# Packed weight stream split into one DRAM input per matrix, with a rewritten sync-engine load schedule and the partial-run switch removed

A Trainium2 kernel in raw Bass, reviewed for correctness before it was run.

## The reference

~~~python
import jax
import jax.numpy as jnp
from jax import lax
import numpy as np
D_MODEL = 2048
BATCH = 1
SEQ = 512
DEPTH = 1
DEC_BATCH = 8
DEC_SEQ = 1
PAST_LEN = 4096
PAGE_SIZE = 128
N_GROUPS = 4
G_WIDTH = D_MODEL // N_GROUPS
A_CONV = 3
RET_HEADS = 4
RET_DK = G_WIDTH // RET_HEADS
RET_DV = G_WIDTH // RET_HEADS
RET_CHUNK = 128
ROPE_BASE = 10000.0
RWKV_HEAD = 64
RWKV_HEADS = G_WIDTH // RWKV_HEAD
W_LORA = 64
A_LORA = 64
G_LORA = 128
SHIFT_W = 3 * G_WIDTH + W_LORA + A_LORA + G_LORA
RWKV_GN_EPS = 64e-5
D_CONV = 31
N_MEM = 256
XA_HEADS = 4
XA_HD = D_MODEL // XA_HEADS
D_FF = 4 * D_MODEL
A_COLS = 3 * G_WIDTH
B_COLS = 4 * G_WIDTH
C_COLS = SHIFT_W
D_COLS = 2 * G_WIDTH
P_IN = A_COLS + B_COLS + C_COLS + D_COLS
EPS = 1e-6
kernel_name = 'hybrid_parallel_groups_decoder_step'
def rmsnorm(x, g):
    xf = x.astype(jnp.float32)
    y = xf * lax.rsqrt(jnp.mean(xf * xf, axis=-1, keepdims=True) + EPS)
    return (y * g.astype(jnp.float32)).astype(x.dtype)
def layernorm_lastdim(x, eps):
    xf = x.astype(jnp.float32)
    mu = jnp.mean(xf, axis=-1, keepdims=True)
    var = jnp.mean(jnp.square(xf - mu), axis=-1, keepdims=True)
    return (xf - mu) * lax.rsqrt(var + eps)
def causal_dwconv(x_ext, w):
    return lax.conv_general_dilated(x_ext, w[:, None, :].astype(x_ext.dtype), window_strides=(1,), padding='VALID', dimension_numbers=('NWC', 'WIO', 'NWC'), feature_group_count=x_ext.shape[-1])
def rotary(x, pos):
    d = x.shape[-1]
    inv = ROPE_BASE ** (-jnp.arange(0, d, 2, dtype=jnp.float32) / d)
    ang = pos.astype(jnp.float32)[:, None] * inv[None, :]
    cos = jnp.cos(ang)[None, :, None, :]
    sin = jnp.sin(ang)[None, :, None, :]
    x1, x2 = jnp.split(x.astype(jnp.float32), 2, axis=-1)
    return jnp.concatenate([x1 * cos - x2 * sin, x2 * cos + x1 * sin], axis=-1)
def retention_log_decay():
    return jnp.log1p(-jnp.exp2(-5.0 - jnp.arange(RET_HEADS, dtype=jnp.float32)))
def retention_chunk(S, qkv, lg):
    q, k, v = qkv
    L = q.shape[1]
    idx = jnp.arange(L, dtype=jnp.float32)
    diff = idx[:, None] - idx[None, :]
    dmat = jnp.where(diff[None] >= 0, jnp.exp(lg[:, None, None] * jnp.maximum(diff, 0.0)[None]), 0.0)
    scores = jnp.einsum('bihd,bjhd->bhij', q, k) * dmat[None]
    inner = jnp.einsum('bhij,bjhe->bihe', scores, v)
    q_dec = jnp.exp(lg[None, :] * (idx[:, None] + 1.0))
    cross = jnp.einsum('bihd,bhde->bihe', q, S) * q_dec[None, :, :, None]
    k_dec = jnp.exp(lg[None, :] * (L - 1.0 - idx[:, None]))
    S_new = jnp.exp(lg * L)[None, :, None, None] * S + jnp.einsum('bjhd,bjhe->bhde', k * k_dec[None, :, :, None], v)
    return S_new, inner + cross
def retention(q, k, v, S0):
    B, L, H, _ = q.shape
    C = RET_CHUNK if L % RET_CHUNK == 0 else L
    n = L // C
    def to_chunks(t):
        return t.reshape(B, n, C, H, t.shape[-1]).swapaxes(0, 1)
    lg = retention_log_decay()
    S, out = lax.scan(lambda S, c: retention_chunk(S, c, lg), S0, (to_chunks(q), to_chunks(k), to_chunks(v)))
    return out.swapaxes(0, 1).reshape(B, L, H, -1), S
def wkv7_scan(S0, r, w, k, v, kk, a):
    def step(S, inp):
        r_t, w_t, k_t, v_t, kk_t, a_t = inp
        sa = jnp.einsum('bhij,bhj->bhi', S, -kk_t)
        S = S * w_t[:, :, None, :] + sa[..., None] * (kk_t * a_t)[:, :, None, :] + v_t[..., None] * k_t[:, :, None, :]
        return S, jnp.einsum('bhij,bhj->bhi', S, r_t)
    def tm(t):
        return jnp.moveaxis(t, 1, 0)
    S, out = lax.scan(step, S0, (tm(r), tm(w), tm(k), tm(v), tm(kk), tm(a)))
    return jnp.moveaxis(out, 0, 1), S
def token_mixers(h, st, p, pos0):
    st_a, st_ret, st_shift, st_wkv, st_d = st
    B, L, _ = h.shape
    f32 = jnp.float32
    dt = h.dtype
    proj = h @ p['w_in']
    pa, pb, pc, pd = jnp.split(proj, [A_COLS, A_COLS + B_COLS, A_COLS + B_COLS + C_COLS], axis=-1)
    a_b, a_c, a_h = jnp.split(pa, 3, axis=-1)
    u = a_c * a_h
    u_ext = jnp.concatenate([st_a.astype(u.dtype), u], axis=1)
    y_a = a_b * causal_dwconv(u_ext, p['conv_a_w'])
    new_a = u_ext[:, -(A_CONV - 1):]
    q, k, v, g = jnp.split(pb, 4, axis=-1)
    pos = pos0 + jnp.arange(L)
    q = rotary(q.reshape(B, L, RET_HEADS, RET_DK), pos)
    k = rotary(k.reshape(B, L, RET_HEADS, RET_DK), pos) * (RET_DK ** -0.5)
    v = v.reshape(B, L, RET_HEADS, RET_DV).astype(f32)
    o_b, new_ret = retention(q, k, v, st_ret.astype(f32))
    y_b = jax.nn.silu(g.astype(f32)) * layernorm_lastdim(o_b, EPS).reshape(B, L, G_WIDTH)
    prev = jnp.concatenate([st_shift[:, None, :].astype(pc.dtype), pc[:, :-1]], axis=1)
    xs = pc + (prev - pc) * p['mu_c']
    new_shift = pc[:, -1]
    r, kc, vc, wl, al, gl = jnp.split(xs, [G_WIDTH, 2 * G_WIDTH, 3 * G_WIDTH, 3 * G_WIDTH + W_LORA, 3 * G_WIDTH + W_LORA + A_LORA], axis=-1)
    w = -jax.nn.softplus(-(p['w0'] + jnp.tanh(wl) @ p['w2'])) - 0.5
    decay = jnp.exp(-jnp.exp(w.astype(f32)))
    a = jax.nn.sigmoid((p['a0'] + al @ p['a2']).astype(f32))
    gate = (jax.nn.sigmoid(gl) @ p['g2']).astype(f32)
    def hs(t):
        return t.astype(f32).reshape(B, L, RWKV_HEADS, RWKV_HEAD)
    kk = hs(kc * p['k_k'])
    kk = kk / jnp.maximum(jnp.sqrt(jnp.sum(kk * kk, axis=-1, keepdims=True)), 1e-12)
    a4 = hs(a)
    k4 = hs(kc.astype(f32) * (1.0 + (a - 1.0) * p['k_a'].astype(f32)))
    r4 = hs(r)
    v4 = hs(vc)
    o_c, new_wkv = wkv7_scan(st_wkv.astype(f32), r4, hs(decay), k4, v4, kk, a4)
    o_c = layernorm_lastdim(o_c, RWKV_GN_EPS).reshape(B, L, G_WIDTH) * p['lnx_g'].astype(f32) + p['lnx_b'].astype(f32)
    bonus = jnp.sum(r4 * k4 * p['r_k'].astype(f32).reshape(RWKV_HEADS, RWKV_HEAD), axis=-1, keepdims=True) * v4
    y_c = (o_c + bonus.reshape(B, L, G_WIDTH)) * gate
    d1, d2 = jnp.split(pd, 2, axis=-1)
    u_d = d1 * jax.nn.sigmoid(d2)
    ud_ext = jnp.concatenate([st_d.astype(u_d.dtype), u_d], axis=1)
    c = causal_dwconv(ud_ext, p['conv_d_w']) + p['conv_d_b']
    c = layernorm_lastdim(c, EPS) * p['ln_d_g'].astype(f32) + p['ln_d_b'].astype(f32)
    y_d = jax.nn.silu(c)
    new_d = ud_ext[:, -(D_CONV - 1):]
    y = jnp.concatenate([y_a.astype(dt), y_b.astype(dt), y_c.astype(dt), y_d.astype(dt)], axis=-1) @ p['w_out']
    new_st = (new_a.astype(st_a.dtype), new_ret.astype(st_ret.dtype), new_shift.astype(st_shift.dtype), new_wkv.astype(st_wkv.dtype), new_d.astype(st_d.dtype))
    return y, new_st
def memory_kv(mem, p):
    B, M, _ = mem.shape
    mn = rmsnorm(mem, p['g_mem'])
    mk = (mn @ p['wk_x']).reshape(B, M, XA_HEADS, XA_HD)
    mv = (mn @ p['wv_x']).reshape(B, M, XA_HEADS, XA_HD)
    return mk, mv
def cross_attention(h, mk, mv, p):
    B, L, _ = h.shape
    q = (h @ p['wq_x']).reshape(B, L, XA_HEADS, XA_HD)
    s = jnp.einsum('blhd,bmhd->bhlm', q.astype(jnp.float32), mk.astype(jnp.float32)) * (XA_HD ** -0.5)
    pr = jax.nn.softmax(s, axis=-1)
    o = jnp.einsum('bhlm,bmhd->blhd', pr, mv.astype(jnp.float32)).reshape(B, L, D_MODEL)
    return o.astype(h.dtype) @ p['wo_x']
def trunk_layer(x, mk, mv, st, p, pos0):
    y, new_st = token_mixers(rmsnorm(x, p['g_mix']), st, p, pos0)
    x = x + y
    x = x + cross_attention(rmsnorm(x, p['g_xa']), mk, mv, p)
    hm = rmsnorm(x, p['g_mlp'])
    x = x + jnp.square(jax.nn.relu(hm @ p['w_up'])) @ p['w_down']
    return x, new_st
def setup_inputs(seed: int = 0) -> dict:
    key = jax.random.key(seed)
    ks = iter(jax.random.split(key, 48))
    def nrm(shape, scale):
        return jax.random.normal(next(ks), shape, jnp.float32) * scale
    def unif(shape, lo, hi):
        return lo + (hi - lo) * jax.random.uniform(next(ks), shape, jnp.float32)
    G = G_WIDTH
    return {
        'x_prompt': nrm((BATCH, SEQ, D_MODEL), 1.0),
        'x_sample': nrm((DEC_BATCH, DEC_SEQ, D_MODEL), 1.0),
        'mem_prompt': nrm((BATCH, N_MEM, D_MODEL), 1.0),
        'state_conv_a': nrm((DEPTH, DEC_BATCH, A_CONV - 1, G), 1.0),
        'state_ret': nrm((DEPTH, DEC_BATCH, RET_HEADS, RET_DK, RET_DV), 1.0),
        'state_shift': nrm((DEPTH, DEC_BATCH, SHIFT_W), 1.0),
        'state_wkv': nrm((DEPTH, DEC_BATCH, RWKV_HEADS, RWKV_HEAD, RWKV_HEAD), 0.5),
        'state_conv_d': nrm((DEPTH, DEC_BATCH, D_CONV - 1, G), 1.0),
        'cache_mem_k': nrm((DEPTH, DEC_BATCH, N_MEM, XA_HEADS, XA_HD), 1.0),
        'cache_mem_v': nrm((DEPTH, DEC_BATCH, N_MEM, XA_HEADS, XA_HD), 1.0),
        'g_mix': 1.0 + nrm((DEPTH, D_MODEL), 0.02),
        'w_in': nrm((DEPTH, D_MODEL, P_IN), D_MODEL ** -0.5),
        'conv_a_w': nrm((DEPTH, A_CONV, G), A_CONV ** -0.5),
        'mu_c': unif((DEPTH, SHIFT_W), 0.0, 1.0),
        'w0': unif((DEPTH, G), -6.0, -1.0),
        'w2': nrm((DEPTH, W_LORA, G), 0.5 * W_LORA ** -0.5),
        'a0': nrm((DEPTH, G), 0.1),
        'a2': nrm((DEPTH, A_LORA, G), A_LORA ** -0.5),
        'g2': nrm((DEPTH, G_LORA, G), G_LORA ** -0.5),
        'k_k': 1.0 + nrm((DEPTH, G), 0.1),
        'k_a': 1.0 + nrm((DEPTH, G), 0.1),
        'r_k': nrm((DEPTH, G), 0.1),
        'lnx_g': 1.0 + nrm((DEPTH, G), 0.02),
        'lnx_b': nrm((DEPTH, G), 0.02),
        'conv_d_w': nrm((DEPTH, D_CONV, G), D_CONV ** -0.5),
        'conv_d_b': nrm((DEPTH, G), 0.02),
        'ln_d_g': 1.0 + nrm((DEPTH, G), 0.02),
        'ln_d_b': nrm((DEPTH, G), 0.02),
        'w_out': nrm((DEPTH, D_MODEL, D_MODEL), D_MODEL ** -0.5),
        'g_xa': 1.0 + nrm((DEPTH, D_MODEL), 0.02),
        'g_mem': 1.0 + nrm((DEPTH, D_MODEL), 0.02),
        'wq_x': nrm((DEPTH, D_MODEL, D_MODEL), D_MODEL ** -0.5),
        'wk_x': nrm((DEPTH, D_MODEL, D_MODEL), D_MODEL ** -0.5),
        'wv_x': nrm((DEPTH, D_MODEL, D_MODEL), D_MODEL ** -0.5),
        'wo_x': nrm((DEPTH, D_MODEL, D_MODEL), D_MODEL ** -0.5),
        'g_mlp': 1.0 + nrm((DEPTH, D_MODEL), 0.02),
        'w_up': nrm((DEPTH, D_MODEL, D_FF), D_MODEL ** -0.5),
        'w_down': nrm((DEPTH, D_FF, D_MODEL), D_FF ** -0.5),
        'g_final': 1.0 + nrm((D_MODEL,), 0.02),
    }
def reference(x_prompt, x_sample, mem_prompt, state_conv_a, state_ret, state_shift, state_wkv, state_conv_d, cache_mem_k, cache_mem_v, g_mix, w_in, conv_a_w, mu_c, w0, w2, a0, a2, g2, k_k, k_a, r_k, lnx_g, lnx_b, conv_d_w, conv_d_b, ln_d_g, ln_d_b, w_out, g_xa, g_mem, wq_x, wk_x, wv_x, wo_x, g_mlp, w_up, w_down, g_final):
    xp = x_prompt
    xs = x_sample
    Bp = x_prompt.shape[0]
    dt = x_prompt.dtype
    conv_a_p, conv_a_s, ret_p, ret_s, shift_p, shift_s = [], [], [], [], [], []
    wkv_p, wkv_s, conv_d_p, conv_d_s, mem_k_p, mem_v_p = [], [], [], [], [], []
    for l in range(DEPTH):
        p = {'g_mix': g_mix[l], 'w_in': w_in[l], 'conv_a_w': conv_a_w[l], 'mu_c': mu_c[l], 'w0': w0[l], 'w2': w2[l], 'a0': a0[l], 'a2': a2[l], 'g2': g2[l], 'k_k': k_k[l], 'k_a': k_a[l], 'r_k': r_k[l], 'lnx_g': lnx_g[l], 'lnx_b': lnx_b[l], 'conv_d_w': conv_d_w[l], 'conv_d_b': conv_d_b[l], 'ln_d_g': ln_d_g[l], 'ln_d_b': ln_d_b[l], 'w_out': w_out[l], 'g_xa': g_xa[l], 'g_mem': g_mem[l], 'wq_x': wq_x[l], 'wk_x': wk_x[l], 'wv_x': wv_x[l], 'wo_x': wo_x[l], 'g_mlp': g_mlp[l], 'w_up': w_up[l], 'w_down': w_down[l]}
        zero_st = (jnp.zeros((Bp, A_CONV - 1, G_WIDTH), dt), jnp.zeros((Bp, RET_HEADS, RET_DK, RET_DV), dt), jnp.zeros((Bp, SHIFT_W), dt), jnp.zeros((Bp, RWKV_HEADS, RWKV_HEAD, RWKV_HEAD), dt), jnp.zeros((Bp, D_CONV - 1, G_WIDTH), dt))
        mk_p, mv_p = memory_kv(mem_prompt, p)
        xp, st_p = trunk_layer(xp, mk_p, mv_p, zero_st, p, 0)
        st_in = (state_conv_a[l], state_ret[l], state_shift[l], state_wkv[l], state_conv_d[l])
        xs, st_s = trunk_layer(xs, cache_mem_k[l], cache_mem_v[l], st_in, p, PAST_LEN)
        conv_a_p.append(st_p[0]); conv_a_s.append(st_s[0])
        ret_p.append(st_p[1]); ret_s.append(st_s[1])
        shift_p.append(st_p[2]); shift_s.append(st_s[2])
        wkv_p.append(st_p[3]); wkv_s.append(st_s[3])
        conv_d_p.append(st_p[4]); conv_d_s.append(st_s[4])
        mem_k_p.append(mk_p); mem_v_p.append(mv_p)
    y_prompt = rmsnorm(xp, g_final)
    y_sample = rmsnorm(xs, g_final)
    return (y_prompt, y_sample, jnp.stack(conv_a_p), jnp.stack(conv_a_s), jnp.stack(ret_p), jnp.stack(ret_s), jnp.stack(shift_p), jnp.stack(shift_s), jnp.stack(wkv_p), jnp.stack(wkv_s), jnp.stack(conv_d_p), jnp.stack(conv_d_s), jnp.stack(mem_k_p), jnp.stack(mem_v_p))
_drawn_inputs = setup_inputs
def setup_inputs(seed=0):
    import zlib
    import numpy as np
    out = dict(_drawn_inputs(seed))
    spreads = {}
    factors = {'lnx_g': 8.0,
     'lnx_b': 8.0,
     'conv_d_b': 5.148,
     'ln_d_g': 8.0,
     'ln_d_b': 8.0,
     'g_xa': 8.0,
     'g_mem': 2.765,
     'g_mlp': 3.536,
     'g_final': 2.857}
    for name, (base, spread) in spreads.items():
        noise = np.random.default_rng([zlib.crc32(name.encode()), seed]).standard_normal(out[name].shape)
        drawn = base * np.exp(spread * noise) if base else spread * noise
        out[name] = jnp.asarray(drawn.astype(out[name].dtype))
    for name, factor in factors.items():
        out[name] = (out[name] * factor).astype(out[name].dtype)
    return out
~~~

## The kernel before

This version passed the check below.

Parts that the change does not touch are left out, as marked.

~~~python
from contextlib import ExitStack
import numpy as np
import concourse.bass as bass
from concourse import mybir
F32 = mybir.dt.float32
F32R = mybir.dt.float32r
ACT = mybir.ActivationFunctionType
ALU = mybir.AluOpType
AX = mybir.AxisListType.X
P = 128
DM = 2048
KT = DM // P
NP = 512
NS = 8
T = NP + NS
H2 = T // 2
NM = 256
G = 512
GT = G // P
UK = 8
RING = 4
NA_T, NB_T, NC_T, ND_T = 12, 16, 14, 8
IN_T = NA_T + NB_T + NC_T + ND_T
C0, B0, D0, A0 = 0, NC_T, NC_T + NB_T, NC_T + NB_T + ND_T
FB = 8
FT = 4 * DM // P // FB
U_KV = 0
U_IN = U_KV + 2 * 2 * KT
U_OUT = U_IN + 2 * IN_T
U_Q = U_OUT + 2 * KT
U_O = U_Q + 2 * KT
U_MLP = U_O + 2 * KT
UNITS = U_MLP + FB * (2 * FT + KT)
CH = 64
LEVELS = 6
RC = 128
TAPS = 31
RWKV_EPS = 64e-5
EPS = 1e-6
PRM = {}
# ... lines 41 to 46 left out
PRM_W = _col
def constants():
# ... lines 49 to 88 left out
    c["eps"] = e
    return {k: np.ascontiguousarray(v, dtype=f) for k, v in c.items()}
CST = {}
_col = 0
for _n, _a in constants().items():
    CST[_n] = (_col, _a.shape[1])
    _col += _a.shape[1]
CST_W = _col
W_COLS = 38400
OFF_X = 2 * KT * T
OFF_ACC = OFF_X + KT * T
OFF_RSTD = OFF_ACC + T
OFF_SQ = OFF_RSTD + T
OFF_STG = OFF_SQ + 2 * T
OFF_MISC = OFF_STG + 2 * T
OFF_Y = W_COLS - KT * T
XA_SCALE = float(512) ** -0.5
LD_SCALE = -float(np.exp(-0.5))
class Lane:
    def __init__(self, eng, sem):
        self.eng, self.sem, self.n, self.base = eng, sem, 0, 0
    def done(self, ins):
        self.n += 1
        ins.then_inc(self.sem, 1)
        self.eng.wait_ge(self.sem, self.base + self.n)
    def tell(self, ins, sem, value):
        ins.then_inc(sem, 1)
        self.eng.wait_ge(sem, value)
def program(nc, A, O, upto):
    ctx = ExitStack()
    with ctx:
        sems = {}
        def S(name):
            if name not in sems:
                sems[name] = ctx.enter_context(nc.semaphore(name))
            return sems[name]
        def at(kind, name):
            parts = ("mem", "x", "o", "m", "f") if kind in ("sq", "acc") else ("mem", "x", "y", "o", "a", "m")
            return parts.index(name) * (KT + (kind == "acc"))
        def sb(name, shape, dt=F32):
            return ctx.enter_context(nc.sbuf_tensor(name, shape, dt))
        raw = sb("raw", [P, RING, UK * P])
        hi = sb("hi", [P, RING, UK * P], F32R)
        lo = sb("lo", [P, RING, UK * P], F32R)
        prm = sb("prm", [P, PRM_W])
        ident, ones, swap, blk, eye2 = (sb(n, [P, CST[n][1]]) for n in ("ident", "ones", "swap", "blk", "eye2"))
        m_lt, m_le, m_lv, notfirst, epst = (sb(n, [P, CST[n][1]]) for n in ("m_lt", "m_le", "m_lv", "notfirst", "eps"))
        with nc.sbuf_tensor("work", [P, W_COLS], F32) as work:
# ... lines 137 to 139 left out
        sb("between", [P, OFF_Y - 2 * KT * T])
        uh = sb("uh", [P, FT, T], F32R)
        ul = sb("ul", [P, FT, T], F32R)
        gp = ctx.enter_context(nc.psum_tensor("gp", [P, 2, 2, 512], F32))
        mp = ctx.enter_context(nc.psum_tensor("mp", [P, 4, 512], F32))
        pt = nc.dram_tensor("proj_scratch", [P, IN_T, T], F32, kind="Internal").ap()
        def wk(off, *dims):
# ... lines 147 to 152 left out
            if len(dims) == 4:
                v = v.rearrange("p (a b c d) -> p a b c d", a=dims[0], b=dims[1], c=dims[2])
            return v
        def pr(name, j):
            c = PRM[name][0] + j
            return prm[:, c:c + 1]
        X = wk(OFF_X, KT, T)
        acc = wk(OFF_ACC, T)
        rstd = wk(OFF_RSTD, T)
        sq = wk(OFF_SQ, 2, T)
        stg = wk(OFF_STG, 2, T)
        Y = wk(OFF_Y, KT, T)
        def halves(ap):
            return ap.rearrange("p (h t) -> p h t", h=2)
        def tile(ap, n):
            if isinstance(n, int):
                return ap[:, n, :]
            return ap[:, bass.ds(n, 1), :].rearrange("p a t -> p (a t)")
        def gphalf(par):
            return gp[:, par, :, 0:H2]
        weights = A["weights"]
        raw_landed = [S(f"raw_landed{s}") for s in range(RING)]
        hi_ready, lo_ready, unit_done, evac = S("hi_ready"), S("lo_ready"), S("unit_done"), S("evac")
        two_halves = ((0, H2), (H2, T))
        def norm_pe(pe, tag, lhsT, src, sqt, joint):
            pe.wait_ge(S(tag + "_src"), 1)
            mean, var = (0, "_mean", src), (2, "_var", sqt)
            steps = [(j, *x) for x in (mean, var) for j in range(GT)] if joint else [(j, *x) for j in range(GT) for x in (mean, var)]
            for j, bank, sem, m in steps:
                if bank == 0 and not joint and j:
                    pe.wait_ge(S(tag + "_xc"), j)
                if bank == 2:
                    pe.wait_ge(S(tag + "_sq"), j + 1)
# ... lines 186 to 204 left out
        def norm_dve(dve, lane, tag, src, sqt, n, joint):
            for j in range(GT):
                dve.wait_ge(S(tag + "_mean"), 1 if joint else j + 1)
                nc.vector.scalar_tensor_tensor(out=halves(src[:, j, :]), in0=mp[:, 0:2, 0:H2], scalar=-1.0 / n,
                                               in1=halves(src[:, j, :]), op0=ALU.mult, op1=ALU.add).then_inc(S(tag + "_xc"), 1)
# ... lines 210 to 241 left out
        def d_dve(dve, lane):
# ... lines 243 to 250 left out
            for k in range(TAPS):
                for j in range(GT):
# ... lines 253 to 256 left out
                    else:
                        dve.wait_ge(lane.sem, first + (k - 1) * GT + j + 1)
                        ins = nc.vector.scalar_tensor_tensor(out=c, in0=x, scalar=w, in1=c, op0=ALU.mult, op1=ALU.add)
                    ins.then_inc(lane.sem, 1)
# ... lines 261 to 531 left out
        def c_pe(pe):
# ... lines 533 to 606 left out
            for n in range(GT):
                pe.wait_ge(S("c_bonus"), GT if n < 2 else GT + n - 1)
                for h, (c0, c1) in enumerate(two_halves):
                    last = nc.tensor.matmul(mp[:, (n % 2) * 2 + h, 0:H2], c_g2[:, n * P:(n + 1) * P], c_sg[:, c0:c1], start=True, stop=True)
                last.then_inc(S("c_gate"), 1)
        def c_dve(dve, lane):
            V = nc.vector
# ... lines 614 to 642 left out
            def by_seq(t):
                return t[:, :, NP:].rearrange("p g b -> p b g").unsqueeze(3).broadcast_to([P, NS, GT, 64])
            sums = cs_v.rearrange("p (b g) -> p b g", b=NS)
            S4, p4, e4 = (t.rearrange(four_d, b=NS) for t in (cs_S, cs_p, cs_e))
            m4 = mp[:, :, :].rearrange("p q (b g j) -> p (q b) g j", b=2, g=GT)
            for n, vec in enumerate((c_kk, c_exc, c_a, c_k, c_r)):
# ... lines 649 to 658 left out
                elif n == 3:
                    lane.done(V.tensor_tensor(p4, m4, by_seq(c_v), ALU.mult))
                    lane.tell(V.tensor_tensor(cs_S, cs_S, cs_p, ALU.add), S("c_s_new"), 1)
                else:
                    lane.done(V.tensor_tensor(p4, S4, m4, ALU.mult))
                    lane.done(V.tensor_reduce(cs_v, cs_p, AX, ALU.add))
            lane.done(V.tensor_copy(c_o[:, :, NP:], sums.rearrange("p b g -> p g b")))
            dve.wait_ge(S("c_area"), 1)
            lane.done(V.memset(work[:, 0:3072], 0.0))
            lane.tell(V.memset(c_S, 0.0), S("c_state"), 1)
            eye4 = over(ident[:, :], GT, P)
            with dve.Fori(0, NP // CH) as i:
                ts = bass.ds(i * CH, CH)
                dve.wait_ge(S("c_g"), i * 3 + 3)
                done = 0
                for x, a, g in ((x_kk, c_kk, g_ex), (x_b, c_a, g_iv), (x_k, c_k, g_iv), (x_v, c_v, None)):
                    for h in range(2):
                        ps, cs_ = slice(64 * h, 64 * h + 64), slice(CH * h, CH * h + CH)
                        if g is None:
                            ins = V.tensor_copy(x[ps, :, cs_], a[ps, :, ts])
                        else:
                            ins = V.tensor_tensor(x[ps, :, cs_], a[ps, :, ts], g[ps, :, :], ALU.mult)
                        ins.then_inc(S("c_x"), 1)
                V.tensor_tensor(r_d, c_r[:, :, ts], g_in, ALU.mult).then_inc(S("c_x"), 1)
                dve.wait_ge(S("c_x"), i * 11 + 9)
                end = g_in[:, :, CH - 1:CH].broadcast_to([P, GT, P])
                V.tensor_tensor(x_bc, x_b, end, ALU.mult).then_inc(S("c_x"), 1)
# ... lines 686 to 701 left out
                for l in range(1, LEVELS):
                    V.tensor_tensor(x_Al, x_A, over(m_lv[:, l * P:(l + 1) * P], GT, P), ALU.mult).then_inc(S("c_Al"), 1)
                    dve.wait_ge(S("c_M"), i * per + 2 * l)
                    if l < LEVELS - 1:
                        dve.wait_ge(S("c_Z"), i * (per - 2) + (2 * l))
                        V.tensor_tensor(x_M, x_M, bank(1, GT, P), ALU.subtract).then_inc(S("c_M"), 1)
                    else:
                        dve.wait_ge(S("c_Z"), i * (per - 2) + (2 * l - 1))
                    V.tensor_tensor(x_MT, x_MT, bank(2, GT, P), ALU.subtract).then_inc(S("c_M"), 1)
# ... lines 711 to 736 left out
                dve.wait_ge(S("c_gate"), j + 1)
                lane.tell(V.tensor_tensor(halves(Y[:, 8 + j, :]), mp[:, (j % 2) * 2:(j % 2) * 2 + 2, 0:H2], halves(c_o[:, j, :]), ALU.mult),
                          S("c_bonus"), GT + j + 1)
        def act_mix(act, lane):
            act.wait_ge(S("stored0"), 16 * (2 * KT + IN_T) // 2 + 16)
            act.wait_ge(S("stored1"), 16 * (2 * KT + IN_T) // 2 + 16)
            d_act(act, lane)
            a_act(act, lane)
            b_act(act, lane)
            c_act(act, lane)
            act.wait_ge(S("c_bonus"), 2 * GT)
            act.wait_ge(S("mix_stored"), 16 * (1 + GT + 2 + 2 + 1 + 1 + 1))
            if upto == "mix":
                act.dma_start(O["y_t"], Y).then_inc(S("y_stored"), 16)
                act.wait_ge(S("y_stored"), 16)
        def pe_mix(pe):
            d_pe(pe)
            pe.wait_ge(S("d_done"), 1)
            b_pe(pe)
            pe.wait_ge(S("b_done"), 1)
            c_pe(pe)
        def dve_mix(dve, lane):
            d_dve(dve, lane)
            a_dve(dve, lane)
            b_dve(dve, lane)
            c_dve(dve, lane)
        k_t = wk(0, KT, NM)
# ... lines 764 to 773 left out
        HT = KT // 4
        def act_attn(act, lane):
            act.wait_ge(unit_done, U_O)
            act.wait_ge(evac, 2 * KT + IN_T + 2 * KT + 2)
            act.dma_start(v_t, O["mem_v"]).then_inc(S("kv_loaded"), 16)
            act.dma_start(k_t, O["mem_k"]).then_inc(S("kv_loaded"), 16)
# ... lines 780 to 785 left out
            for n in range(2 * NS):
                if n >= 2:
                    act.wait_ge(S("cache_used"), n - 1)
                act.dma_start(s_kv[n % 2], A["cache_k" if n < NS else "cache_v"][n % NS]).then_inc(S(f"cache_loaded{n % 2}"), 16)
                if n == NS + 1:
                    act.wait_ge(S("s_bias"), 1)
                    nc.scalar.activation(s_r[0:32, :], mp[0:32, 2, 0:NM], ACT.Exp, scale=XA_SCALE, bias=s_m[0:32, 1:2],
                                         accum_out=s_m[0:32, 2:3]).then_inc(S("s_exp"), 1)
        def pe_attn(pe):
# ... lines 795 to 802 left out
            pe.wait_ge(S("v_nat"), 8)
            pe.wait_ge(evac, 2 * KT + IN_T + 2 * KT + 2)
            for h in range(4):
                if h:
# ... lines 807 to 855 left out
        def dve_attn(dve, lane):
            V = nc.vector
# ... lines 858 to 876 left out
            lane.tell(V.tensor_scalar(s_m[0:32, 1:2], s_m[0:32, 0:1], -XA_SCALE, None, ALU.mult), S("s_bias"), 1)
            dve.wait_ge(S("s_exp"), 1)
            lane.done(V.reciprocal(s_m[0:32, 2:3], s_m[0:32, 2:3]))
            lane.tell(V.tensor_scalar(s_r[0:32, :], s_r[0:32, :], s_m[0:32, 2:3], None, ALU.mult), S("s_norm"), 1)
            dve.wait_ge(S("s_trb"), 1)
            lane.tell(V.tensor_copy(s_pt, mp[:, 3, 0:64].rearrange("p (m c) -> p m c", m=2)), S("s_ptc"), 1)
            dve.wait_ge(S("cache_used"), 2 * NS)
            lane.done(V.tensor_copy(Y[:, :, NP:], mp[:, 1, 0:KT * NS].rearrange("p (k b) -> p k b", k=KT)))
            lane.tell(V.memset(s_m[0:32, 3:4], 0.0), S("attn_done"), 1)
        block = ctx.enter_context(nc.Block())
        @block.sync
        def _(sp):
            bodies = (UNITS if upto == 'all' else U_OUT + RING) // RING
            for s in range(RING):
                sp.dma_start(raw[:, s, :], weights[s]).then_inc(raw_landed[s], 16)
            with sp.Fori(1, bodies) as i:
                for s in range(RING):
                    u = i * RING + s
                    sp.wait_ge(hi_ready, u - (RING - 1))
                    sp.wait_ge(lo_ready, u - (RING - 1))
                    sp.dma_start(raw[:, s, :], weights[bass.ds(u, 1)].rearrange("a p n -> (a p) n")).then_inc(raw_landed[s], 16)
        @block.gpsimd
        def _(pool):
            with pool.Fori(0, (UNITS if upto == 'all' else U_OUT + RING) // RING) as i:
                for s in range(RING):
                    pool.wait_ge(hi_ready, i * RING + (s + 1))
                    nc.gpsimd.tensor_tensor(lo[:, s, :], raw[:, s, :], hi[:, s, :].bitcast(F32), ALU.subtract).then_inc(lo_ready, 1)
        @block.tensor
        def _(pe):
            def product(t, par, units, u, moving, cols, first=True):
                pe.wait_ge(evac, t + 1)
                last_unit = len(units) - 1
                for q, (s, k0) in enumerate(units):
                    pe.wait_ge(lo_ready, u + (q + 1))
                    for kt in range(UK):
                        wh = hi[:, s, kt * P:(kt + 1) * P]
                        wl = lo[:, s, kt * P:(kt + 1) * P]
                        mh, ml = moving(k0 + kt)
                        for w, m, a, b in ((wh, mh, kt == 0 and q == 0, False), (wh, ml, False, False),
                                           (wl, mh, False, kt == UK - 1 and q == last_unit)):
                            for h, (c0, c1) in enumerate(cols):
                                last = nc.tensor.matmul(gp[:, par, h, 0:c1 - c0], w, m[:, c0:c1], start=a, stop=b)
                    last.then_inc(unit_done, 1)
            def x_moving(k):
                return xh[:, k, :], xl[:, k, :]
            def u_moving(k):
                return uh[:, k, :], ul[:, k, :]
            two = ((0, H2), (H2, T))
            def gemm(tiles, t0, u0, cols=two):
                with pe.Fori(0, tiles // 2) as i:
                    for s in range(2):
                        product(i * 2 + (t0 + s), s, ((2 * s, 0), (2 * s + 1, UK)), i * 4 + (u0 + 2 * s), x_moving, cols)
            def sum_squares(name, n, cols):
                pe.wait_ge(S("acc"), n + at("acc", name))
                for h, (c0, c1) in enumerate(cols):
                    last = nc.tensor.matmul(mp[:, h, 0:c1 - c0], ones[:, :], acc[:, c0:c1], start=True, stop=True)
                return last
            mem = ((0, NM),)
            pe.wait_ge(S("const_loaded"), 16 * 11)
            sum_squares("mem", KT + 1, mem).then_inc(S("ss"), 1)
            pe.wait_ge(S("xl"), KT + at("xl", "mem"))
            gemm(2 * KT, 0, U_KV, mem)
            sum_squares("x", KT + 1, two).then_inc(S("ss"), 1)
            pe.wait_ge(S("xl"), KT + at("xl", "x"))
            gemm(IN_T, 2 * KT, U_IN)
            if upto == "in":
                return
            pe_mix(pe)
            if upto == "mix":
                return
            pe.wait_ge(S("xl"), KT + at("xl", "y"))
            t0 = 2 * KT + IN_T
            gemm(KT, t0, U_OUT)
            sum_squares("o", KT + 1, two).then_inc(S("ss"), 1)
            pe.wait_ge(S("xl"), KT + at("xl", "o"))
            gemm(KT, t0 + KT, U_Q)
            pe_attn(pe)
            pe.wait_ge(S("xl"), KT + at("xl", "a"))
            gemm(KT, t0 + 2 * KT, U_O)
            sum_squares("m", KT + 1, two).then_inc(S("ss"), 1)
            pe.wait_ge(S("xl"), KT + at("xl", "m"))
            t0 += 3 * KT
            with pe.Fori(0, FB) as f:
                for j in range(FT // 2):
                    for s in range(2):
                        product(f * (FT + KT) + (t0 + 2 * j + s), s, ((2 * s, 0), (2 * s + 1, UK)),
                                f * (2 * FT + KT) + (U_MLP + 4 * j + 2 * s), x_moving, two)
                with pe.Fori(0, KT // 4) as j:
                    for s in range(4):
                        if s == 0:
                            pe.wait_ge(S("ul"), f * FT + (FT + 2))
                        product(f * (FT + KT) + j * 4 + (t0 + FT + s), s % 2, ((s, 0),),
                                f * (2 * FT + KT) + j * 4 + (U_MLP + 2 * FT + s), u_moving, two)
            sum_squares("f", KT + 1, two).then_inc(S("ss"), 1)
        @block.scalar
        def _(act):
            lane = Lane(act, S("act_lane"))
            def split(i, ubase, s):
                act.wait_ge(raw_landed[s], i * 16 + 16 * (ubase // RING + 1))
                if not (isinstance(i, int) and ubase + RING * i < RING):
                    act.wait_ge(unit_done, i * RING + (ubase + s - (RING - 1)))
                nc.scalar.activation(hi[:, s, :], raw[:, s, :], ACT.Copy).then_inc(hi_ready, 1)
            def squares_and_hi(name, src, n, g, do_sq=True):
                for k in range(KT):
# ... lines 981 to 985 left out
                    nc.scalar.activation(xh[:, k, 0:n], src(k), ACT.Copy, scale=sc).then_inc(S("xh"), 1)
            def root(k, n, mean, cols):
                act.wait_ge(S("ss"), k)
                for h, (c0, c1) in enumerate(cols):
# ... lines 990 to 1002 left out
            squares_and_hi("mem", lambda k: X[:, k, 0:NM], NM, "g_mem")
            for s in range(RING):
                split(0, 0, s)
            root(1, NM, DM, ((0, NM),))
            def store_loop(tiles, t0, u0, dst, n, sem):
                with act.Fori(0, tiles // 2) as i:
                    for s in range(2):
                        split(i, u0 + RING, 2 * s)
                        split(i, u0 + RING, 2 * s + 1)
                        act.wait_ge(evac, i * 2 + (t0 + s + 3))
                        act.dma_start(dst(i * 2 + s), stg[:, s, 0:n]).then_inc(S(f"{sem}{s}"), 16)
            store_loop(KT, 0, U_KV, lambda n: O["mem_k"][:, bass.ds(n, 1), :].rearrange("p a t -> p (a t)"), NM, "stored")
            with act.Fori(0, KT // 2) as i:
                for s in range(2):
                    split(i, U_KV + 2 * KT + RING, 2 * s)
                    split(i, U_KV + 2 * KT + RING, 2 * s + 1)
                    act.wait_ge(evac, i * 2 + (KT + s + 3))
                    act.dma_start(O["mem_v"][:, bass.ds(i * 2 + s, 1), :].rearrange("p a t -> p (a t)"),
                                  stg[:, s, 0:NM]).then_inc(S(f"stored{s}"), 16)
            act.wait_ge(unit_done, U_IN)
            act.wait_ge(S("xl"), KT + at("xl", "mem"))
            act.dma_start(X, A["x_t"]).then_inc(S("x_loaded"), 16)
            act.wait_ge(S("x_loaded"), 16)
            squares_and_hi("x", lambda k: X[:, k, :], T, "g_mix")
            root(2, T, DM, two)
            store_loop(IN_T, 2 * KT, U_IN, lambda n: pt[:, bass.ds(n, 1), :].rearrange("p a t -> p (a t)"), T, "stored")
            if upto == "in":
                act.wait_ge(S("stored0"), 16 * (2 * KT + IN_T) // 2 + 16)
                act.wait_ge(S("stored1"), 16 * (2 * KT + IN_T) // 2 + 16)
                return
            act_mix(act, lane)
            if upto == "mix":
                return
            act.dma_start(X, A["x_t"]).then_inc(S("x_loaded"), 16)
            squares_and_hi("y", lambda k: Y[:, k, :], T, None, do_sq=False)
            def residual_loop(tiles, t0, u0, name):
                with act.Fori(0, tiles // 2) as i:
                    for s in range(2):
                        split(i, u0 + RING, 2 * s)
                        split(i, u0 + RING, 2 * s + 1)
                        act.wait_ge(evac, i * 2 + (t0 + s + 3))
                        act.wait_ge(S("acc"), (i * 2 + (s + 1)) + at("acc", name))
                        nc.scalar.activation(sq[:, s, :], tile(X, i * 2 + s), ACT.Square).then_inc(S("sq"), 1)
            t0 = 2 * KT + IN_T
            residual_loop(KT, t0, U_OUT, "o")
            def rescale(name):
                act.wait_ge(S("acc"), (KT + 1) + at("acc", name[0]))
# ... lines 1050 to 1052 left out
                root(name[3], T, DM, two)
            rescale(("o", "g_xa", U_Q, 3))
            with act.Fori(0, KT // 2) as i:
                for s in range(RING):
                    split(i, U_Q + RING, s)
            act_attn(act, lane)
            act.wait_ge(S("attn_done"), 1)
            squares_and_hi("a", lambda k: Y[:, k, :], T, None, do_sq=False)
            residual_loop(KT, t0 + 2 * KT, U_O, "m")
            rescale(("m", "g_mlp", U_MLP, 4))
            t0 += 3 * KT
            hid = wk(OFF_MISC, 2, T)
            usq = wk(OFF_SQ, 2, T)
            per = 2 * FT + KT
            def mlp_block(f, peel):
                for j in range(FT // 2):
                    for s in range(2):
                        for q in range(2):
                            split(f * (per // RING) + (j + 1), U_MLP, 2 * s + q)
                        act.wait_ge(evac, f * (FT + KT) + (t0 + 2 * j + s + 3))
                        act.wait_ge(S("ul"), f * FT + (2 * j + s + 1))
                        nc.scalar.activation(usq[:, s, :], hid[:, s, :], ACT.Square).then_inc(S("usq"), 1)
                        act.wait_ge(S("usq"), f * FT + (2 * j + s + 1))
                        nc.scalar.activation(uh[:, 2 * j + s, :], usq[:, s, :], ACT.Copy).then_inc(S("uh"), 1)
                for j in range(KT // 4):
# ... lines 1078 to 1084 left out
            for k in range(KT):
                if k == 0:
                    act.wait_ge(evac, t0 + FB * (FT + KT) + 2)
                if k >= 2:
                    act.wait_ge(S("acc"), k + at("acc", "f"))
                nc.scalar.activation(sq[:, k % 2, :], X[:, k, :], ACT.Square).then_inc(S("sq"), 1)
            root(5, T, DM, two)
            act.wait_ge(S("y_final"), KT)
            act.dma_start(O["y_t"], X).then_inc(S("y_stored"), 16)
            act.wait_ge(S("y_stored"), 16)
            act.wait_ge(S("stored0"), 16 * (2 * KT + IN_T) // 2 + 16)
            act.wait_ge(S("stored1"), 16 * (2 * KT + IN_T) // 2 + 16)
        @block.vector
        def _(dve):
            lane = Lane(dve, S("dve_lane"))
            nc.vector.memset(stg[:, 0, 0:1], 0.0).then_inc(evac, 2)
            nc.vector.memset(stg[:, 0, 1:2], 0.0).then_inc(S("stored0"), 16)
            nc.vector.memset(stg[:, 1, 0:1], 0.0).then_inc(S("stored1"), 16)
            dve.wait_ge(evac, 2)
            dve.wait_ge(S("stored0"), 16)
            dve.wait_ge(S("stored1"), 16)
            dve.wait_ge(S("const_loaded"), 16 * 11)
            def accumulate(name, k, n):
# ... lines 1108 to 1110 left out
            def lows(name, src, n, g, do_sq=True):
                if do_sq:
                    nc.vector.memset(acc[:, 0:n], 0.0).then_inc(S("acc"), 1)
                for k in range(KT):
                    dve.wait_ge(S("xh"), (k + 1) + at("xh", name))
                    if g:
                        nc.vector.scalar_tensor_tensor(out=xl[:, k, 0:n], in0=src(k), scalar=pr(g, k), in1=xh[:, k, 0:n].bitcast(F32),
                                                       op0=ALU.mult, op1=ALU.subtract).then_inc(S("xl"), 1)
                    else:
                        nc.vector.tensor_tensor(xl[:, k, 0:n], src(k), xh[:, k, 0:n].bitcast(F32), ALU.subtract).then_inc(S("xl"), 1)
                    if do_sq:
                        accumulate(name, k, n)
            def invert(k, n):
                dve.wait_ge(S("root"), k)
                lane.done(nc.vector.reciprocal(rstd[:, 0:n], rstd[:, 0:n]))
            def stage_loop(tiles, t0, u0, n):
                with dve.Fori(0, tiles // 2) as i:
                    for s in range(2):
                        dve.wait_ge(unit_done, i * 4 + (u0 + 2 * s + 2))
                        dve.wait_ge(S(f"stored{s}"), i * 16 + (16 * t0 // 2 + 16))
                        if n == NM:
                            nc.vector.tensor_tensor(stg[:, s, 0:n], gp[:, s, 0, 0:n], rstd[:, 0:n], ALU.mult).then_inc(evac, 1)
                        else:
                            nc.vector.tensor_tensor(halves(stg[:, s, :]), gphalf(s), halves(rstd[:, :]), ALU.mult).then_inc(evac, 1)
            dve.wait_ge(S("mem_loaded"), 16)
            lows("mem", lambda k: X[:, k, 0:NM], NM, "g_mem")
            invert(1, NM)
            stage_loop(2 * KT, 0, U_KV, NM)
            dve.wait_ge(S("x_loaded"), 16)
            lows("x", lambda k: X[:, k, :], T, "g_mix")
            invert(2, T)
            stage_loop(IN_T, 2 * KT, U_IN, T)
            if upto == "in":
                return
            dve_mix(dve, lane)
            if upto == "mix":
                return
            lows("y", lambda k: Y[:, k, :], T, None, do_sq=False)
            dve.wait_ge(S("x_loaded"), 32)
            def residual_loop(tiles, t0, u0, name):
                nc.vector.memset(acc[:, :], 0.0).then_inc(S("acc"), 1)
                with dve.Fori(0, tiles // 2) as i:
                    for s in range(2):
                        dve.wait_ge(unit_done, i * 4 + (u0 + 2 * s + 2))
                        x = halves(tile(X, i * 2 + s))
                        nc.vector.tensor_tensor(x, gphalf(s), x, ALU.add).then_inc(evac, 1)
                        dve.wait_ge(S("sq"), (i * 2 + (s + 1)) + at("sq", name))
                        dve.wait_ge(S("acc"), (i * 2 + (s + 1)) + at("acc", name))
                        nc.vector.tensor_tensor(acc[:, :], acc[:, :], sq[:, s, :], ALU.add).then_inc(S("acc"), 1)
            def lows_of_x(name, g):
                for k in range(KT):
                    dve.wait_ge(S("xh"), (k + 1) + at("xh", name))
                    nc.vector.scalar_tensor_tensor(out=xl[:, k, :], in0=X[:, k, :], scalar=pr(g, k), in1=xh[:, k, :].bitcast(F32),
                                                   op0=ALU.mult, op1=ALU.subtract).then_inc(S("xl"), 1)
            t0 = 2 * KT + IN_T
            residual_loop(KT, t0, U_OUT, "o")
            lows_of_x("o", "g_xa")
            invert(3, T)
            with dve.Fori(0, KT // 2) as i:
                for s in range(2):
                    dve.wait_ge(unit_done, i * 4 + (U_Q + 2 * s + 2))
                    nc.vector.tensor_tensor(halves(tile(Y, i * 2 + s)), gphalf(s), halves(rstd[:, :]), ALU.mult).then_inc(evac, 1)
            dve_attn(dve, lane)
            lows("a", lambda k: Y[:, k, :], T, None, do_sq=False)
            residual_loop(KT, t0 + 2 * KT, U_O, "m")
            lows_of_x("m", "g_mlp")
            invert(4, T)
            t0 += 3 * KT
            hid = wk(OFF_MISC, 2, T)
            usq = wk(OFF_SQ, 2, T)
            per = 2 * FT + KT
            nc.vector.memset(stg[:, 0, 0:1], 0.0).then_inc(S("ul"), 2)
            dve.wait_ge(S("ul"), 2)
            with dve.Fori(0, FB) as f:
                for j in range(FT // 2):
                    for s in range(2):
                        n = 2 * j + s
                        dve.wait_ge(unit_done, f * per + (U_MLP + 4 * j + 2 * s + 2))
                        nc.vector.scalar_tensor_tensor(out=halves(hid[:, s, :]), in0=gphalf(s), scalar=0.0, in1=halves(rstd[:, :]),
                                                       op0=ALU.max, op1=ALU.mult).then_inc(evac, 1)
                        dve.wait_ge(S("uh"), f * FT + (n + 1))
                        nc.vector.tensor_tensor(ul[:, n, :], usq[:, s, :], uh[:, n, :].bitcast(F32), ALU.subtract).then_inc(S("ul"), 1)
                with dve.Fori(0, KT // 4) as j:
                    for s in range(4):
                        dve.wait_ge(unit_done, f * per + j * 4 + (U_MLP + 2 * FT + s + 1))
                        x = halves(tile(X, j * 4 + s))
                        nc.vector.tensor_tensor(x, gphalf(s % 2), x, ALU.add).then_inc(evac, 1)
            dve.wait_ge(evac, t0 + FB * (FT + KT) + 2)
            nc.vector.memset(acc[:, :], 0.0).then_inc(S("acc"), 1)
            for k in range(KT):
# ... lines 1201 to 1205 left out
_COLS = {"A": (0, 1536), "B": (1536, 3584), "C": (3584, 5376), "D": (5376, 6400)}
def _tiles(a):
    a = np.asarray(a)
    a = a.reshape(a.shape[:-1] + (a.shape[-1] // P, P))
    return np.moveaxis(np.moveaxis(a, -1, 0), -1, 1)
def _untile(a):
    a = np.moveaxis(np.moveaxis(a, 1, -1), 0, -1)
    return a.reshape(a.shape[:-2] + (-1,))
def _units(w, k_tiles):
    k, n = w.shape
    u = w.reshape(k_tiles // UK, UK, P, n // P, P).transpose(3, 0, 2, 1, 4)
    return u.reshape(-1, P, UK * P)
def _layout(i):
    c = np.ascontiguousarray
    w_in = i["w_in"][0]
    parts = [_units(i["wk_x"][0], KT), _units(i["wv_x"][0], KT)]
    parts += [_units(w_in[:, _COLS[g][0]:_COLS[g][1]], KT) for g in "CBDA"]
    parts += [_units(i[n][0], KT) for n in ("w_out", "wq_x", "wo_x")]
    for f in range(FB):
        cols = slice(f * FT * P, (f + 1) * FT * P)
        parts += [_units(i["w_up"][0][:, cols], KT), _units(i["w_down"][0][cols], FT)]
    prm = {n: i[n][0] for n in ("g_mix", "g_xa", "g_mem", "g_mlp", "mu_c", "w0", "a0", "k_k", "k_a", "r_k", "lnx_g",
                                "lnx_b", "conv_a_w", "conv_d_b", "ln_d_g", "ln_d_b")}
    prm = {n: _tiles(a).reshape(P, -1) if a.ndim == 1 else a.reshape(-1, GT, P).transpose(2, 0, 1).reshape(P, -1)
           for n, a in prm.items()}
    prm["g_final"] = _tiles(i["g_final"])
    prm["conv_d_w"] = i["conv_d_w"][0].reshape(TAPS, GT, P).transpose(2, 1, 0).reshape(P, -1)
    x = np.concatenate([i["x_prompt"][0], i["x_sample"][:, 0]], 0)
    return {
        "weights": np.concatenate(parts, 0),
        "params": c(np.concatenate([prm[n] for n in PRM], 1)),
        "consts": np.concatenate(list(constants().values()), 1),
        "x_t": c(_tiles(x)),
        "mem_t": c(_tiles(i["mem_prompt"][0])),
        "lora_wa": np.concatenate([i["w2"][0], i["a2"][0]], 0),
        "lora_g2": c(i["g2"][0]),
        "st_a": c(i["state_conv_a"][0].reshape(NS, 2, GT, P).transpose(3, 2, 1, 0)),
        "st_d": c(i["state_conv_d"][0].reshape(NS, TAPS - 1, GT, P).transpose(3, 2, 0, 1)),
        "st_shift": c(_tiles(i["state_shift"][0])),
        "st_ret": c(i["state_ret"][0].transpose(2, 0, 1, 3)),
        "st_wkv": c(i["state_wkv"][0].reshape(NS, GT, 2, 64, 64).transpose(2, 3, 0, 1, 4).reshape(P, NS * GT, 64)),
        "cache_k": c(i["cache_mem_k"][0].reshape(NS, NM, KT, P).transpose(0, 3, 2, 1).reshape(NS, P, -1)),
        "cache_v": c(i["cache_mem_v"][0].reshape(NS, 2, P, KT * P).transpose(0, 2, 1, 3).reshape(NS, P, -1)),
    }
_OUT = {"y_t": (P, KT, T), "mem_k": (P, KT, NM), "mem_v": (P, KT, NM), "conv_a_p": (P, GT, 2), "conv_a_s": (P, GT, 2, NS),
        "conv_d_p": (P, GT, TAPS - 1), "conv_d_s": (P, GT, NS, TAPS - 1), "shift": (P, NC_T, 1 + NS),
        "ret_p": (P, GT, P), "ret_s": (P, NS, GT, P), "wkv_p": (P, GT, P), "wkv_s": (P, NS * GT, 64)}
def kernel(**inputs):
    import concourse.bacc as bacc
    from concourse.bass_utils import run_bass_kernel_spmd
    arrays = _layout({n: np.asarray(a) for n, a in inputs.items()})
    nc = bacc.Bacc("TRN2", target_bir_lowering=False, num_devices=1)
    dev_in = {n: nc.dram_tensor(f"in_{n}", a.shape, F32, kind="ExternalInput").ap() for n, a in arrays.items()}
    dev_out = {n: nc.dram_tensor(f"out_{n}", s, F32, kind="ExternalOutput").ap() for n, s in _OUT.items()}
    program(nc, dev_in, dev_out, 'all')
    r = run_bass_kernel_spmd(nc, [{f"in_{n}": a for n, a in arrays.items()}], core_ids=[0]).results[0]
    o = {n: r[f"out_{n}"] for n in _OUT}
    shift = _untile(o["shift"])
    y = _untile(o["y_t"])
    wkv_p = np.stack([o["wkv_p"][64 * h:64 * h + 64, :, 64 * h:64 * h + 64] for h in range(2)], 0)
    return (
        y[None, :NP], y[NP:, None],
        o["conv_a_p"].transpose(2, 1, 0).reshape(1, 1, 2, G),
        o["conv_a_s"].transpose(3, 2, 1, 0).reshape(1, NS, 2, G),
        o["ret_p"].transpose(1, 0, 2)[None, None], o["ret_s"].transpose(1, 2, 0, 3)[None],
        shift[None, :1], shift[None, 1:],
        wkv_p.transpose(2, 0, 3, 1).reshape(1, 1, 8, 64, 64),
# ... lines 1273 to 1278 left out
~~~

## The change

The packed "weights" input is replaced by eight inputs, one per weight matrix, each already cut into [128, 1024] units. The sync engine now walks them in the order the matmuls consume them, with one loop per matrix and a nested loop that alternates `w_up` and `w_down` blocks for the MLP. The global unit number still drives the ring waits, so the other engines need no change. The `upto` debugging switch and an unused local are dropped.

~~~diff
--- before.py
+++ after.py
@@ -113,9 +113,9 @@
         self.eng.wait_ge(self.sem, self.base + self.n)
     def tell(self, ins, sem, value):
         ins.then_inc(sem, 1)
         self.eng.wait_ge(sem, value)
-def program(nc, A, O, upto):
+def program(nc, A, O):
     ctx = ExitStack()
     with ctx:
         sems = {}
         def S(name):
@@ -169,9 +169,8 @@
                 return ap[:, n, :]
             return ap[:, bass.ds(n, 1), :].rearrange("p a t -> p (a t)")
         def gphalf(par):
             return gp[:, par, :, 0:H2]
-        weights = A["weights"]
         raw_landed = [S(f"raw_landed{s}") for s in range(RING)]
         hi_ready, lo_ready, unit_done, evac = S("hi_ready"), S("lo_ready"), S("unit_done"), S("evac")
         two_halves = ((0, H2), (H2, T))
         def norm_pe(pe, tag, lhsT, src, sqt, joint):
@@ -669,9 +668,8 @@
             eye4 = over(ident[:, :], GT, P)
             with dve.Fori(0, NP // CH) as i:
                 ts = bass.ds(i * CH, CH)
                 dve.wait_ge(S("c_g"), i * 3 + 3)
-                done = 0
                 for x, a, g in ((x_kk, c_kk, g_ex), (x_b, c_a, g_iv), (x_k, c_k, g_iv), (x_v, c_v, None)):
                     for h in range(2):
                         ps, cs_ = slice(64 * h, 64 * h + 64), slice(CH * h, CH * h + CH)
                         if g is None:
@@ -745,11 +743,8 @@
             b_act(act, lane)
             c_act(act, lane)
             act.wait_ge(S("c_bonus"), 2 * GT)
             act.wait_ge(S("mix_stored"), 16 * (1 + GT + 2 + 2 + 1 + 1 + 1))
-            if upto == "mix":
-                act.dma_start(O["y_t"], Y).then_inc(S("y_stored"), 16)
-                act.wait_ge(S("y_stored"), 16)
         def pe_mix(pe):
             d_pe(pe)
             pe.wait_ge(S("d_done"), 1)
             b_pe(pe)
@@ -885,20 +880,30 @@
             lane.tell(V.memset(s_m[0:32, 3:4], 0.0), S("attn_done"), 1)
         block = ctx.enter_context(nc.Block())
         @block.sync
         def _(sp):
-            bodies = (UNITS if upto == 'all' else U_OUT + RING) // RING
+            def load(w, n, u, s):
+                sp.wait_ge(hi_ready, u - (RING - 1))
+                sp.wait_ge(lo_ready, u - (RING - 1))
+                sp.dma_start(raw[:, s, :], w[bass.ds(n, 1)].rearrange("a p n -> (a p) n")).then_inc(raw_landed[s], 16)
             for s in range(RING):
-                sp.dma_start(raw[:, s, :], weights[s]).then_inc(raw_landed[s], 16)
-            with sp.Fori(1, bodies) as i:
-                for s in range(RING):
-                    u = i * RING + s
-                    sp.wait_ge(hi_ready, u - (RING - 1))
-                    sp.wait_ge(lo_ready, u - (RING - 1))
-                    sp.dma_start(raw[:, s, :], weights[bass.ds(u, 1)].rearrange("a p n -> (a p) n")).then_inc(raw_landed[s], 16)
+                sp.dma_start(raw[:, s, :], A["w_k"][s]).then_inc(raw_landed[s], 16)
+            for name, u0, first in (("w_k", U_KV, 1), ("w_v", U_KV + 2 * KT, 0), ("w_in", U_IN, 0), ("w_out", U_OUT, 0),
+                                    ("w_q", U_Q, 0), ("w_o", U_O, 0)):
+                with sp.Fori(first, A[name].shape[0] // RING) as i:
+                    for s in range(RING):
+                        load(A[name], i * RING + s, i * RING + (u0 + s), s)
+            with sp.Fori(0, FB) as f:
+                u = f * (2 * FT + KT)
+                with sp.Fori(0, 2 * FT // RING) as i:
+                    for s in range(RING):
+                        load(A["w_up"], f * (2 * FT) + i * RING + s, u + i * RING + (U_MLP + s), s)
+                with sp.Fori(0, KT // RING) as i:
+                    for s in range(RING):
+                        load(A["w_down"], f * KT + i * RING + s, u + i * RING + (U_MLP + 2 * FT + s), s)
         @block.gpsimd
         def _(pool):
-            with pool.Fori(0, (UNITS if upto == 'all' else U_OUT + RING) // RING) as i:
+            with pool.Fori(0, UNITS // RING) as i:
                 for s in range(RING):
                     pool.wait_ge(hi_ready, i * RING + (s + 1))
                     nc.gpsimd.tensor_tensor(lo[:, s, :], raw[:, s, :], hi[:, s, :].bitcast(F32), ALU.subtract).then_inc(lo_ready, 1)
         @block.tensor
@@ -938,13 +943,9 @@
             gemm(2 * KT, 0, U_KV, mem)
             sum_squares("x", KT + 1, two).then_inc(S("ss"), 1)
             pe.wait_ge(S("xl"), KT + at("xl", "x"))
             gemm(IN_T, 2 * KT, U_IN)
-            if upto == "in":
-                return
             pe_mix(pe)
-            if upto == "mix":
-                return
             pe.wait_ge(S("xl"), KT + at("xl", "y"))
             t0 = 2 * KT + IN_T
             gemm(KT, t0, U_OUT)
             sum_squares("o", KT + 1, two).then_inc(S("ss"), 1)
@@ -1025,15 +1026,9 @@
             act.wait_ge(S("x_loaded"), 16)
             squares_and_hi("x", lambda k: X[:, k, :], T, "g_mix")
             root(2, T, DM, two)
             store_loop(IN_T, 2 * KT, U_IN, lambda n: pt[:, bass.ds(n, 1), :].rearrange("p a t -> p (a t)"), T, "stored")
-            if upto == "in":
-                act.wait_ge(S("stored0"), 16 * (2 * KT + IN_T) // 2 + 16)
-                act.wait_ge(S("stored1"), 16 * (2 * KT + IN_T) // 2 + 16)
-                return
             act_mix(act, lane)
-            if upto == "mix":
-                return
             act.dma_start(X, A["x_t"]).then_inc(S("x_loaded"), 16)
             squares_and_hi("y", lambda k: Y[:, k, :], T, None, do_sq=False)
             def residual_loop(tiles, t0, u0, name):
                 with act.Fori(0, tiles // 2) as i:
@@ -1139,13 +1134,9 @@
             dve.wait_ge(S("x_loaded"), 16)
             lows("x", lambda k: X[:, k, :], T, "g_mix")
             invert(2, T)
             stage_loop(IN_T, 2 * KT, U_IN, T)
-            if upto == "in":
-                return
             dve_mix(dve, lane)
-            if upto == "mix":
-                return
             lows("y", lambda k: Y[:, k, :], T, None, do_sq=False)
             dve.wait_ge(S("x_loaded"), 32)
             def residual_loop(tiles, t0, u0, name):
                 nc.vector.memset(acc[:, :], 0.0).then_inc(S("acc"), 1)
@@ -1216,24 +1207,21 @@
     u = w.reshape(k_tiles // UK, UK, P, n // P, P).transpose(3, 0, 2, 1, 4)
     return u.reshape(-1, P, UK * P)
 def _layout(i):
     c = np.ascontiguousarray
-    w_in = i["w_in"][0]
-    parts = [_units(i["wk_x"][0], KT), _units(i["wv_x"][0], KT)]
-    parts += [_units(w_in[:, _COLS[g][0]:_COLS[g][1]], KT) for g in "CBDA"]
-    parts += [_units(i[n][0], KT) for n in ("w_out", "wq_x", "wo_x")]
-    for f in range(FB):
-        cols = slice(f * FT * P, (f + 1) * FT * P)
-        parts += [_units(i["w_up"][0][:, cols], KT), _units(i["w_down"][0][cols], FT)]
+    w_in = np.concatenate([i["w_in"][0][:, _COLS[g][0]:_COLS[g][1]] for g in "CBDA"], 1)
     prm = {n: i[n][0] for n in ("g_mix", "g_xa", "g_mem", "g_mlp", "mu_c", "w0", "a0", "k_k", "k_a", "r_k", "lnx_g",
                                 "lnx_b", "conv_a_w", "conv_d_b", "ln_d_g", "ln_d_b")}
     prm = {n: _tiles(a).reshape(P, -1) if a.ndim == 1 else a.reshape(-1, GT, P).transpose(2, 0, 1).reshape(P, -1)
            for n, a in prm.items()}
     prm["g_final"] = _tiles(i["g_final"])
     prm["conv_d_w"] = i["conv_d_w"][0].reshape(TAPS, GT, P).transpose(2, 1, 0).reshape(P, -1)
     x = np.concatenate([i["x_prompt"][0], i["x_sample"][:, 0]], 0)
     return {
-        "weights": np.concatenate(parts, 0),
+        "w_k": c(_units(i["wk_x"][0], KT)), "w_v": c(_units(i["wv_x"][0], KT)), "w_in": c(_units(w_in, KT)),
+        "w_out": c(_units(i["w_out"][0], KT)), "w_q": c(_units(i["wq_x"][0], KT)), "w_o": c(_units(i["wo_x"][0], KT)),
+        "w_up": c(_units(i["w_up"][0], KT)),
+        "w_down": np.concatenate([_units(i["w_down"][0][f * FT * P:(f + 1) * FT * P], FT) for f in range(FB)], 0),
         "params": c(np.concatenate([prm[n] for n in PRM], 1)),
         "consts": np.concatenate(list(constants().values()), 1),
         "x_t": c(_tiles(x)),
         "mem_t": c(_tiles(i["mem_prompt"][0])),
@@ -1256,9 +1244,9 @@
     arrays = _layout({n: np.asarray(a) for n, a in inputs.items()})
     nc = bacc.Bacc("TRN2", target_bir_lowering=False, num_devices=1)
     dev_in = {n: nc.dram_tensor(f"in_{n}", a.shape, F32, kind="ExternalInput").ap() for n, a in arrays.items()}
     dev_out = {n: nc.dram_tensor(f"out_{n}", s, F32, kind="ExternalOutput").ap() for n, s in _OUT.items()}
-    program(nc, dev_in, dev_out, 'all')
+    program(nc, dev_in, dev_out)
     r = run_bass_kernel_spmd(nc, [{f"in_{n}": a for n, a in arrays.items()}], core_ids=[0]).results[0]
     o = {n: r[f"out_{n}"] for n in _OUT}
     shift = _untile(o["shift"])
     y = _untile(o["y_t"])
~~~

## The check

The check is the build for the chip, then a run in the instruction-level simulator with its race detector on. The run must end, and the outputs must be finite and agree with the reference within bounds. The ways it can end:

A. it passes
B. a data race: two accesses to the same memory (SBUF, PSUM or DRAM) that nothing orders, a PSUM bank conflict among them
C. a semaphore race: a wait that different increments can meet, or an increment or clear that is not ordered with a wait and can change what the wait sees
D. deadlock or hang: instructions wait on each other for ever, whether the build finds the cycle, the simulator stops, or the run times out
E. NaN or inf turns up in an output or on the way
F. wrong values: finite, but they differ from the reference by more than the check allows
G. a read of memory that was never written or still holds another tile's data, or an access out of bounds
H. the build refuses the kernel: no space, an operand or instruction that the hardware rules do not allow, or a check of the builder such as low-precision accumulation
I. the chip stops the program with an error

## The review, before the run

**Unit numbering, the main risk.** With KT = 16, IN_T = 50, FT = 8 and FB = 8, the constants are U_KV 0, U_IN 64, U_OUT 164, U_Q 196, U_O 228, U_MLP 260 and UNITS 516. The new loops must issue global units 0 to 515 once each, in order.
- `w_k` has 32 units. The prologue takes 0–3, and `Fori(1, 8)` with `u = i * RING + s` takes 4–31.
- `w_v` starts at `U_KV + 2 * KT` = 32 and runs 8 trips, 32–63.
- `w_in` has 100 units, 25 trips, 64–163. 100 divides by 4, so no tail is lost.
- `w_out`, `w_q` and `w_o` run 8 trips each: 164–195, 196–227, 228–259.
- In the MLP, block f starts at 260 + 32f. `w_up` gives 4 trips (offsets 0–15) and `w_down` 4 trips (offsets 16–31). The last unit is 260 + 224 + 31 = 515.

Every start is a multiple of 4, so ring slot `s` always equals unit mod 4. That is what `split` and `product` assume.

**Local indices.** `f * (2 * FT) + i * RING + s` peaks at 112 + 12 + 3 = 127, in a `w_up` of 128 units. `f * KT + i * RING + s` peaks at 127, in a `w_down` of 8 × 16 = 128 units. Nothing goes out of bounds.

**Host layout.** `_units` orders by output tile, then K half.
- For `w_up` whole, tile n owns units 2n and 2n+1. Block f (tiles 8f to 8f+7) is therefore units 16f to 16f+15, the same bytes as the old per-block slice.
- `w_down` must stay sliced by rows per block, and it is: each [1024, 2048] slice gives 16 one-unit tiles.
- `w_in` is concatenated by columns in the order "CBDA" before tiling. All boundaries are multiples of 128 (1536, 3584, 5376), so the tile order equals the old concatenation.
- Everything stays float32.

**Ring buffer `raw`.** The writer is the SP DMA. The readers are the scalar copy into `hi` and the gpsimd subtract into `lo`. `sp.wait_ge(hi_ready, u - (RING - 1))` and the same wait on `lo_ready` require units 0 to u-4 to be finished, so the slot's old occupant has been fully read. `u` is the global number in every call, so the waits do not restart with each matrix. The smallest is 4 - 3 = 1.

**`raw_landed[s]`.** Per slot there are 8 + 8 + 25 + 8 + 8 + 8 = 65 DMAs before the MLP and 8 × 8 = 64 in it. The total is 129, or 2064 in increments, matching UNITS // RING. The scalar wait `i * 16 + 16 * (ubase // RING + 1)` sees the same sequence as before. Each slot has its own semaphore with one DMA in flight, so DMAs finishing out of order cannot satisfy another's wait; the Trainium skill's DMA page asks for exactly one semaphore per in-flight slot.

**Other engines.** Gpsimd keeps `UNITS // RING` = 129 trips. `hi`, `lo`, the `gp` banks, `unit_done` and `evac` are untouched. No arithmetic or PSUM access changes, so numerics stay as they were.

**Removed branches.** Every visible `upto` test compared against "in", "mix" or "all", and the kernel always passed 'all'. The removed stores and returns were dead on that path. `y_stored` is still used by the final store. `weights` was read only by the sync block. `done = 0` has no visible use; its loop counts with explicit `c_x` values.

**Least trusted place.** The nested SP loops use a two-variable expression as a DRAM offset in `bass.ds(n, 1)`, and the outer-loop `u = f * (2 * FT + KT)` is shared by two sibling inner loops. Two-variable expressions are already lowered for waits (`f * (FT + KT) + j * 4 + ...`), and single-variable DRAM offsets already drove the weight DMAs. Sequential loops and nesting already exist on the PE and vector engines. `f` is constant across both inner loops, so a reused product of it stays valid. Only a builder limit could bite here.

**Chances.** A 0.91, B 0.01, C 0.01, D 0.02, E 0.005, F 0.015, G 0.01, H 0.015, I 0.005.

Forecast: A

## The result

The version passed the check.

## Why

The stream that the other engines consume is the same as before. What has changed is the DRAM tensor that each unit is fetched from and the sync engine's loops that fetch it, so the pass rests on numbering, host order and ring waits.

**Unit numbers.** With U_KV 0, U_IN 64, U_OUT 164, U_Q 196, U_O 228 and U_MLP 260, the loops issue 4 prologue units, then `w_k` to 31, `w_v` to 63, `w_in` to 163, `w_out` to 195, `w_q` to 227 and `w_o` to 259. The MLP adds 8 blocks of 16 + 16 units and ends at 260 + 7·32 + 31 = 515. That is 516 units, which is UNITS. Each matrix holds a whole multiple of RING units, so `A[name].shape[0] // RING` drops none and `s` stays unit mod 4. A unit count not divisible by 4 would have left a tail unloaded.

**The first matrix.** The tuple gives `w_k` a `first` of 1 because the prologue has loaded its units 0 to 3. With 0 there, the waits for those units would be for `u - (RING - 1)` ≤ 0.

**Reuse of `raw`.** Two accesses must be over before slot `s` is refilled: the scalar engine's copy to `hi` and the gpsimd subtract into `lo`. `sp.wait_ge(hi_ready, u - (RING - 1))` and its `lo_ready` twin require units 0 to u−4 to be done on both engines, and unit u−4 was the slot's last occupant. This holds because `u` is global: the callers pass `i * RING + (u0 + s)`, or in the MLP `u + i * RING + (U_MLP + s)` and `u + i * RING + (U_MLP + 2 * FT + s)`. Passing the local index to the waits as well would have made them ask for too low a count in every matrix after the first.

**Landing counts.** Each slot gets 65 DMAs before the MLP and 64 in it, 129 in all. That equals the gpsimd loop's `UNITS // RING` trips and the sequence `split` waits for.

**Host order.** `_units` puts output tiles outermost and K chunks next. `w_up` can therefore be tiled whole: block f's tiles 8f to 8f+7 are units 16f to 16f+15, as `f * (2 * FT) + i * RING + s` expects. `w_down` cannot. Tiled whole, it would hold 8 K chunks for tile 0 first, while the device wants one chunk for all 16 tiles per block, and the result would be finite but wrong. The change keeps the slice `[f * FT * P:(f + 1) * FT * P]` per block. `w_in` keeps the "CBDA" column order, and every group boundary is a multiple of 128.

**Removed code.** `kernel` passed `'all'`, so the printed `upto` branches were dead on that path.

The earlier version passed the same check, which supports everything untouched. The pass also shows that the builder accepts a DRAM offset made of two loop variables and a constant; the printed code before the change had that form only in waits. The slips above were not run, so their outcomes are reasoned from the code. The left-out lines were not examined.

## On a chip

No chip run is shown, so real DMA delays and the speed of the new nested loops on the sync engine remain open. The ring's ordering does not rest on timing: each slot has its own semaphore with one load in flight, and the Trainium skill's page "DMA: Bandwidth & Descriptors" says that only the full count of 16 means all data has landed.

## The review in hindsight

The review was right, and the deciding step was listing the global unit range of every loop up to 515 and checking that each start is a multiple of 4. That one table gave the slot match and is the ground for the separate checks of the ring waits and the landing counts. The host-layout step separated `w_up`, which may be tiled whole, from `w_down`, which must stay sliced, where a wrong-value fault could most easily have hidden.

Its least trusted place, the two-variable DRAM offset in `bass.ds(n, 1)`, was left as a builder risk on the strength of similar forms elsewhere in the code. The pass settled it.

One step was stated more briefly than it deserves. "Each slot has its own semaphore with one DMA in flight" depends on the `hi_ready` wait, because `split` raises `hi_ready` only after waiting on that slot's `raw_landed`. The review quoted the wait under another heading and did not join the two, though the conclusion holds.

## What to carry to other kernels

When one packed stream is split into several tensors, keep two numbers apart: the local index that addresses the tensor and the global count that drives the semaphore waits. Write out the global range of every loop, including the prologue, and check that the ranges meet without gap or overlap and keep the ring slot equal to the count modulo the ring size. For each tensor, also compare the host's packing order with the order of use, since a matrix tiled whole gives a blocked schedule contiguous blocks when the blocked dimension is outermost in the packing, and otherwise needs per-block slices or a different index.
